# A change to a kernel

A Trainium2 kernel in Tile. Each change is traced through the code before it is run; then its result is given, and at the end why.

## The inputs

From the reference program:

~~~python
D_MODEL = 2048
BATCH = 1
SEQ = 256
DEPTH = 1
D_MIX = D_MODEL
RWKV_HEAD = 64
RWKV_WIDTH = D_MIX // 2
RWKV_HEADS = RWKV_WIDTH // RWKV_HEAD
DECAY_LORA = 64
AAA_LORA = 64
GATE_LORA = 160
GN_EPS = 64e-5
QK_NOPE = 128
QK_ROPE = 64
V_HEAD = 128
MLA_WIDTH = D_MIX - RWKV_WIDTH
MLA_HEADS = MLA_WIDTH // V_HEAD
Q_LORA = 512
KV_LORA = 512
ROPE_THETA = 10000.0
Q_BLOCK = 128
D_FF = 5632
CONV_W = 3
NORM_EPS = 1e-6
NEG_INF = -1e30
IN_SPLITS = (RWKV_WIDTH, RWKV_WIDTH, RWKV_WIDTH, DECAY_LORA, AAA_LORA, GATE_LORA,
             Q_LORA, KV_LORA, QK_ROPE)
D_IN = sum(IN_SPLITS)
RWKV_SHIFT_DIM = 3 * RWKV_WIDTH + DECAY_LORA + AAA_LORA + GATE_LORA
kernel_name = 'hybrid_rwkv7_mla_convglu'
~~~

The reference program's inputs, by name, type and shape:

~~~text
x: float32 [1, 256, 2048]
positions: int32 [1, 256]
attn_norm_g: float32 [1, 2048]
w_in: float32 [1, 2048, 4448]
rwkv_mu: float32 [1, 3360]
rwkv_w0: float32 [1, 1024]
rwkv_w2: float32 [1, 64, 1024]
rwkv_a0: float32 [1, 1024]
rwkv_a2: float32 [1, 64, 1024]
rwkv_g2: float32 [1, 160, 1024]
rwkv_k_k: float32 [1, 1024]
rwkv_k_a: float32 [1, 1024]
rwkv_r_k: float32 [1, 16, 64]
rwkv_gn_w: float32 [1, 1024]
rwkv_gn_b: float32 [1, 1024]
mla_q_norm_g: float32 [1, 512]
mla_w_uq: float32 [1, 512, 1536]
mla_kv_norm_g: float32 [1, 512]
mla_w_ukv: float32 [1, 512, 2048]
w_out: float32 [1, 2048, 2048]
ffn_norm_g: float32 [1, 2048]
ffn_w_gate: float32 [1, 2048, 5632]
ffn_w_up: float32 [1, 2048, 5632]
ffn_conv_w: float32 [1, 3, 5632]
ffn_conv_b: float32 [1, 5632]
ffn_w_down: float32 [1, 5632, 2048]
final_norm_g: float32 [2048]
~~~

## The kernel

This version passes the check below.

~~~python
import math
from contextlib import ExitStack
import numpy as np
import concourse.bass as bass
import concourse.tile as tile
from concourse import mybir
from concourse._compat import with_exitstack
F32 = mybir.dt.float32
F32R = mybir.dt.float32r
BF16 = mybir.dt.bfloat16
I32 = mybir.dt.int32
AF = mybir.ActivationFunctionType
ALU = mybir.AluOpType
AX = mybir.AxisListType
P = 128
T = 256
DM = 2048
KT = DM // P
F = 5632
NFT = F // P
NIN = 35
EPS = 1e-6
GN_EPS = 64e-5
EXPH = math.exp(-0.5)
SC = 192.0 ** -0.5
MAGIC = 12582912.0
VOFF = {}
_o = 0
for _n, _w in (("ag", 16), ("mu", 27), ("w0", 8), ("a0", 8), ("kk", 8), ("ka", 8), ("rk", 8),
               ("qg", 4), ("kvg", 4), ("fg", 16), ("c0", NFT), ("c1", NFT), ("c2", NFT), ("cb", NFT)):
    VOFF[_n] = _o
    _o += _w
NVEC = _o
C_ID, C_MK, C_CAUS, C_BLK, C_INVF, C_SGN, NCST = 0, 128, 256, 384, 386, 387, 388
def _two_pi_parts():
    from fractions import Fraction
    tp = Fraction(314159265358979323846264338327950288419716939937510, 10 ** 50) * 2
    out = []
    for lsb in (9, 21, 33):
        c = Fraction(int(tp * 2 ** lsb), 2 ** lsb)
        out.append(float(c))
        tp -= c
    c3r = Fraction(out[2]) + tp
    return out[0], out[1], out[2], float(c3r), float(tp)
@with_exitstack
def hybrid_layer(ctx: ExitStack, tc: tile.TileContext, a: dict, out: bass.AP):
    nc = tc.nc
    V, S, PE = nc.vector, nc.scalar, nc.tensor
    PSUM = bass.MemoryType.PSUM
    sb = ctx.enter_context(tc.tile_pool(name="sb", bufs=1))
    ps = ctx.enter_context(tc.tile_pool(name="ps", bufs=1, space=PSUM))
    dr = ctx.enter_context(tc.tile_pool(name="dr", bufs=1, space=bass.MemoryType.DRAM))
    uid = [0]
    def nm(s):
        uid[0] += 1
        return f"{s}{uid[0]}"
    NT2, NAT, NS4, NRAW, NHI, NLO, NMM, NCH, NT1 = 3, 2, 21, 3, 3, 3, 3, 3, 5
    def s4(dt=F32, n="s4"):
        return sb.tile([P, 1024], dt, tag="s4", name=nm(n), bufs=NS4)
    def sv(n):
        return sb.tile([P, 1024], F32, tag="sv", name=nm(n), bufs=3)
    def a8(n, dt=F32R):
        return sb.tile([P, 8, T], dt, tag="a8", name=nm(n), bufs=4)
    def hl4(n):
        return a8(n).rearrange("p (k s) t -> p k s t", s=2)
    def t1(n, w=T, dt=F32):
        return sb.tile([P, 260], dt, tag="t1", name=nm(n), bufs=NT1)[:, :w]
    def t2(n, w=T, dt=F32):
        return sb.tile([P, 384], dt, tag="t2", name=nm(n), bufs=NT2)[:, :w]
    def st(n, w):
        return sb.tile([P, 32], F32, tag="st", name=nm(n), bufs=8)[:, :w]
    def mm(n="mm"):
        return ps.tile([P, 512], F32, tag="mm", name=nm(n), bufs=NMM)
    def ch(n="ch"):
        return ps.tile([P, 512], F32, tag="ch", name=nm(n), bufs=NCH)
    def at(n="at"):
        return ps.tile([P, 512], F32, tag="at", name=nm(n), bufs=NAT)
    def con(shape, n, dt=F32):
        return sb.tile(shape, dt, name=n, bufs=1)
    pad = con([P, 8], "pad")
    nc.gpsimd.memset(pad, 0.0)
    xT = a["xT"]
    xs_ = [hl4("x") for _ in range(4)]
    pad2 = con([P, 8], "pad2")
    nc.gpsimd.memset(pad2, 0.0)
    vec = con([P, NVEC], "vec")
    cst = con([P, NCST], "cst")
    def vv(name, i, rows=slice(0, P)):
        return vec[rows, VOFF[name] + i:VOFF[name] + i + 1]
    ident = cst[:, C_ID:C_ID + P]
    gmask = cst[:, C_MK:C_MK + P]
    blk2 = cst[:, C_BLK:C_BLK + 2]
    nc.scalar.dma_start(vec, a["vec"])
    def piece(src, dst=None, eng=None):
        raw = sb.tile([P, 1024], F32, tag="raw", name=nm("raw"), bufs=NRAW)
        last_w[0] = nc.sync.dma_start(raw, src).ins
        if dst is None:
            hi = sb.tile([P, 1024], F32R, tag="hi", name=nm("hi"), bufs=NHI)
            lo = sb.tile([P, 1024], F32R, tag="lo", name=nm("lo"), bufs=NLO)
        else:
            hi, lo = (dst.rearrange("p k t -> p (k t)")[:, q * 1024:(q + 1) * 1024] for q in range(2))
        S.copy(hi, raw)
        sub = (eng or V).tensor_tensor(lo, raw, hi.bitcast(F32), ALU.subtract).ins
        if eng is None:
            last_lo[0] = sub
        return hi, lo
    def xsplit(g):
        raw = s4(n="xraw").rearrange("p (k t) -> p k t", k=4)
        nc.sync.dma_start(raw, xT[:, g * 4:(g + 1) * 4, :])
        for j in range(4):
            k = g * 4 + j
            h = xs_[g][:, j, 0, :]
            S.activation(h, raw[:, j, :], AF.Copy, scale=vv("ag", k))
            last_x[0] = V.scalar_tensor_tensor(xs_[g][:, j, 1, :], raw[:, j, :], vv("ag", k),
                                               h.bitcast(F32), ALU.mult, ALU.subtract).ins
        return raw
    last_w, last_lo, last_x = [None], [None], [None]
    pend = []
    def flush(every=False):
        now = [f for n, f in pend if n == 0 or every]
        pend[:] = [(n - 1, f) for n, f in pend if n > 0 and not every]
        for f in now:
            f()
    def prod_b(acc, pieces, act, kt0, n, first, last):
        hi, lo = pieces
        for j in range(n):
            PE.matmul(acc, hi[:, j * P:(j + 1) * P], act(kt0 + j), start=first and j == 0, stop=False,
                      skip_group_check=True)
        for j in range(n):
            PE.matmul(acc[:, :T], lo[:, j * P:(j + 1) * P], act(kt0 + j)[:, 0, :], start=False,
                      stop=last and j == n - 1, skip_group_check=True)
    def joined(dst, acc, scale, rows=slice(0, P)):
        S.copy(dst, acc[rows, T:])
        V.tensor_tensor(dst, acc[rows, :T], dst, ALU.add)
        V.tensor_tensor(dst, dst, scale[rows], ALU.mult)
    def prod_a(accs, pieces, act_hi, act_lo, kt0, n, first, last, tbs=(0, 1)):
        hi, lo = pieces
        for j in range(n):
            wh, wl = hi[:, j * 512:(j + 1) * 512], lo[:, j * 512:(j + 1) * 512]
            for tb in tbs:
                ah = act_hi(kt0 + j)[:, tb * P:(tb + 1) * P]
                al = act_lo(kt0 + j)[:, tb * P:(tb + 1) * P]
                PE.matmul(accs[tb], ah, wh, start=first and j == 0, stop=False)
                PE.matmul(accs[tb], ah, wl, start=False, stop=False)
                PE.matmul(accs[tb], al, wh, start=False, stop=last and j == n - 1)
    x_hl = lambda k: xs_[k // 4][:, k % 4, :, :]
    def in_tile(i, pf=mm):
        acc = pf()
        for h in range(2):
            eng = nc.gpsimd if h and 17 <= i < 25 else None
            prod_b(acc, piece(a["win"][i, h], eng=eng), x_hl, h * 8, 8, h == 0, h == 1)
        flush()
        return acc
    def rsqrt(src, scale, eps, w, eng=None, part=None):
        e = eng or nc.gpsimd
        m, y, t = st("rm", w), st("ry", w), st("rt", w)
        if part is None:
            e.tensor_scalar(m, src, 0.5 * scale, 0.5 * eps, ALU.mult, ALU.add)
        else:
            e.tensor_scalar(part, part, 0.5 * scale, 0.5 * eps, ALU.mult, ALU.add)
            e.tensor_scalar(m, src, 0.5 * scale, part, ALU.mult, ALU.add)
        e.tensor_scalar(y.bitcast(I32), m.bitcast(I32), -0.5, float(0x5f3759df - 2 ** 22 - 2 ** 31), ALU.mult, ALU.add)
        for _ in range(3):
            if e is V and w == 1:
                V.scalar_tensor_tensor(t, y, m, y, ALU.mult, ALU.mult)
            else:
                e.tensor_tensor(t, y, y, ALU.mult)
                e.tensor_tensor(t, t, m, ALU.mult)
            if e is V:
                V.scalar_tensor_tensor(y, t, -1.5, y, ALU.add, ALU.mult)
            else:
                e.tensor_scalar(t, t, -1.5, None, ALU.add)
                e.tensor_tensor(y, y, t, ALU.mult)
        return y
    def bcast(rs, dst, pf=ch, tf=t1):
        pb = pf("rsb")
        for tb in range(2):
            dg = tf("dg", P)
            V.tensor_scalar(dg, ident, rs[:, tb:tb + 1], None, ALU.mult)
            PE.matmul(pb[:, tb * P:(tb + 1) * P], ones, dg, start=True, stop=True)
        return V.tensor_copy(dst, pb[:, :T]).ins
    def sq_acc(pss, sq, first, last):
        for tb in range(2):
            PE.matmul(pss[tb][:, 0:2], sq[:, tb * P:(tb + 1) * P], ones[:, 0:2], start=first, stop=last)
    def sq_rs(pss, n):
        m = st("ssm", 2)
        for tb in range(2):
            V.tensor_copy(m[:, tb:tb + 1], pss[tb][:, 0:1])
        return rsqrt(m, 1.0 / n, EPS, 2)
    cosR = con([P, T], "cosR")
    sinR = con([P, T], "sinR")
    def rope_tables():
        rp = [t2("rp", 384) for _ in range(3)]
        wide = s4(n="rw")
        posi = s4(n="rposi")[:, 0:T]
        nc.gpsimd.dma_start(posi.bitcast(I32), a["pos"].broadcast_to([P, T]))
        c1, c2, c3, c3r, c4r = _two_pi_parts()
        tpi = 2.0 * math.pi
        ang, k0, kh, lo = (wide[:, i * T:(i + 1) * T] for i in range(4))
        w, sn, cn = (u[:, :T] for u in rp)
        with tc.issue_after(last_x[0]):
            V.tensor_copy(ang, posi.bitcast(I32))
        V.tensor_scalar(ang, ang, cst[:, C_INVF:C_INVF + 1], None, ALU.mult)
        def rnd(dst, src, scale):
            V.tensor_scalar(dst, src, scale, MAGIC, ALU.mult, ALU.add)
            V.tensor_scalar(dst, dst, MAGIC, None, ALU.subtract)
        def fms(k, c, x=ang, o=ang):
            V.scalar_tensor_tensor(o, k, -c, x, ALU.mult, ALU.add)
        e24, e12 = 2.0 ** 24, 2.0 ** 12
        rnd(k0, ang, 1.0 / (tpi * e24))
        fms(k0, c1 * e24)
        fms(k0, c2 * e24)
        rnd(kh, ang, 1.0 / (tpi * e12))
        fms(kh, c1 * e12)
        fms(kh, c2 * e12)
        fms(k0, c3 * e24)
        V.tensor_scalar(lo, kh, c3r * e12, None, ALU.mult)
        V.scalar_tensor_tensor(lo, k0, c4r * e24, lo, ALU.mult, ALU.add)
        V.tensor_tensor(w, ang, lo, ALU.subtract)
        rnd(w, w, 1.0 / tpi)
        fms(w, c1)
        fms(w, c2)
        V.tensor_tensor(ang, ang, lo, ALU.subtract)
        fms(w, c3r)
        V.tensor_scalar(ang, ang, 3.1415925, -3.1415925, ALU.min, ALU.max)
        S.activation(sinR, ang, AF.Sin, scale=cst[:, C_SGN:C_SGN + 1])
        S.activation(cn, ang, AF.Sin, scale=0.5)
        S.activation(cn, cn, AF.Square)
        V.tensor_scalar(cosR, cn, -2.0, 1.0, ALU.mult, ALU.add)
    def sigmoid_(t, rows=slice(0, P)):
        S.activation(t[rows], t[rows], AF.Tanh, scale=0.5)
        V.tensor_scalar(t[rows], t[rows], 0.5, 0.5, ALU.mult, ALU.add)
    ones = con([P, P], "ones")
    nc.gpsimd.memset(ones, 1.0)
    wps = at("wps")
    for _ in range(20):
        PE.matmul(wps[:, :P], ones, ones, start=True, stop=True)
    hb = [con([P, 260], f"hb{i}") for i in range(2)]
    for u in hb:
        nc.gpsimd.memset(u[:, 0:2], 0.0)
    hbn = [0]
    def hbuf():
        hbn[0] += 1
        return hb[hbn[0] % 2][:, 0:258]
    early = s4(n="early")
    cmask = early[:, 3 * T:4 * T]
    nc.gpsimd.memset(cmask, 1.0)
    nc.gpsimd.memset(cmask.rearrange("p (c t) -> p c t", t=64)[:, :, 0:1], 0.0)
    warm = st("warm", 2)
    S.activation(warm, ones[:, 0:2], AF.Sin)
    acc0 = [mm(), mm(), at()]
    pcs = {}
    wt0 = (0, 25, 26)
    ssx = st("ssx", 4)
    kacc = {}
    def sums(h):
        for tb in range(2):
            t, o = s4(n="xt"), h * 2 + tb
            nc.sync.dma_start(t, a["x"][tb * P:(tb + 1) * P, h * 1024:(h + 1) * 1024])
            S.activation(t, t, AF.Square, accum_out=ssx[:, o:o + 1])
    with tc.manual_schedule(engines={mybir.EngineType.SP}):
        for g in range(4):
            xsplit(g)
            if g == 0:
                nc.scalar.dma_start(cst, a["cst"])
            if g % 2 == 0:
                for i in range(2):
                    pcs[i, g // 2] = piece(a["win"][wt0[i], g // 2])
            for i in range(2):
                hl = tuple(u[:, (g % 2) * 512:(g % 2 + 1) * 512] for u in pcs[i, g // 2])
                prod_b(acc0[i], hl, x_hl, g * 4, 4, g == 0, g == 3)
        for h in range(2):
            prod_b(acc0[2], piece(a["win"][26, h]), x_hl, h * 8, 8, h == 0, h == 1)
        sums(0)
        kacc[0] = in_tile(1)
        dve0 = last_lo[0]
        sums(1)
        kacc[1] = in_tile(2, ch)
        rsB = sb.tile([P, T], F32, tag="rsB", name="rsB", bufs=1)
        V.tensor_tensor(ssx[:, 0:2], ssx[:, 0:2], ssx[:, 2:4], ALU.add)
        bcast(rsqrt(ssx[:, 0:2], 1.0 / DM, EPS, 2, V), rsB)
        kacc[2] = in_tile(3, ch)
        rope_tables()
        lora = s4(n="lora")
        nc.sync.dma_start(lora, a["lora"])
    om_mu = con([P, 27], "om_mu")
    nkk = con([P, 8], "nkk")
    hkk = con([P, 8], "hkk")
    hka = con([P, 8], "hka")
    om_ka = con([P, 8], "om_ka")
    hw0 = con([P, 16], "hw0")
    brk = con([P, 8, 2], "brk")
    with tc.issue_after(dve0):
        V.tensor_scalar(om_mu, vec[:, VOFF["mu"]:VOFF["mu"] + 27], -1.0, 1.0, ALU.mult, ALU.add)
        V.tensor_scalar(nkk, vec[:, VOFF["kk"]:VOFF["kk"] + 8], -1.0, None, ALU.mult)
        V.tensor_scalar(hkk, vec[:, VOFF["kk"]:VOFF["kk"] + 8], 0.5, None, ALU.mult)
        V.tensor_scalar(hka, vec[:, VOFF["ka"]:VOFF["ka"] + 8], 0.5, None, ALU.mult)
        V.tensor_scalar(om_ka, vec[:, VOFF["ka"]:VOFF["ka"] + 8], -0.5, 1.0, ALU.mult, ALU.add)
        V.tensor_scalar(hw0, vec[:, VOFF["w0"]:VOFF["w0"] + 16], 0.5, None, ALU.mult)
        V.tensor_tensor(brk, vec[:, VOFF["rk"]:VOFF["rk"] + 8].unsqueeze(2).broadcast_to([P, 8, 2]),
                        blk2.unsqueeze(1).broadcast_to([P, 8, 2]), ALU.mult)
    cmb = con([P, 3 * P], "cmb", BF16)
    nc.gpsimd.memset(cmb[:, P:2 * P], 0.0)
    idb = con([P, P], "idb", BF16)
    with tc.issue_after(dve0):
        for b in (0, 2):
            V.tensor_copy(cmb[:, b * P:(b + 1) * P], cst[:, C_CAUS:C_CAUS + P])
        V.tensor_copy(idb, ident)
    def shifted(acc, i, rows=slice(0, P), dst=None):
        h = hbuf()[:, 1:258]
        joined(h[rows, 1:257], acc, rsB, rows)
        o = t1("sh") if dst is None else dst
        S.activation(o[rows], h[rows, 1:257], AF.Copy, scale=om_mu[rows, i:i + 1])
        V.scalar_tensor_tensor(o[rows], h[rows, 0:256], vv("mu", i, rows), o[rows], ALU.mult, ALU.add)
        return o
    sg1 = con([P, T], "sg1")
    sg2 = con([P, T], "sg2")
    kpe = [con([P, T], f"kpe{h}") for h in range(2)]
    for h in range(2):
        nc.gpsimd.memset(kpe[h], 0.0)
    wa = shifted(acc0[0], 0, dst=early[:, 2 * T:3 * T])
    S.activation(wa[0:64], wa[0:64], AF.Tanh)
    shifted(acc0[1], 25, dst=sg1)
    sigmoid_(sg1)
    AR = [s4(n="AR").rearrange("p (g c s t) -> p g c s t", g=2, c=4, s=2) for _ in range(4)]
    BK = [s4(n="BK").rearrange("p (g c s t) -> p g c s t", g=2, c=4, s=2) for _ in range(4)]
    PC = con([P, 8, 4], "PC")
    def kv_(pp, g):
        return BK[pp][:, g, :, 0, :]
    def bv_(pp, g):
        return BK[pp][:, g, :, 1, :]
    def decay(pp):
        tw, ta, pi = (s4(n=u)[:, 0:2 * T] for u in ("tw", "ta", "pi"))
        pw, pa = ch("lw"), ch("la")
        for g in range(2):
            p = pp * 2 + g
            cs = slice(g * T, (g + 1) * T)
            for rows, dst in ((slice(0, 64), pw), (slice(64, 128), pa)):
                PE.matmul(dst[:, cs], lora[rows, p * P:(p + 1) * P], wa[rows], start=g == 0, stop=True,
                          skip_group_check=True)
        for g in range(2):
            p = pp * 2 + g
            cs = slice(g * T, (g + 1) * T)
            S.activation(tw[:, cs], pw[:, cs], AF.Tanh, bias=hw0[:, p:p + 1], scale=0.5)
            S.activation(ta[:, cs], pa[:, cs], AF.Tanh, bias=hw0[:, 8 + p:9 + p], scale=0.5)
        S.activation(tw, tw, AF.Copy, bias=0.5, scale=0.5)
        for g in range(2):
            cs = slice(g * T, (g + 1) * T)
            V.tensor_tensor_scan(tw[:, cs], cmask, tw[:, cs], 0.0, ALU.mult, ALU.add)
        S.activation(pi, tw, AF.Exp, scale=EXPH)
        S.activation(AR[pp][:, :, :, 1, :], tw.rearrange("p (g c t) -> p g c t", g=2, t=64), AF.Exp, scale=-EXPH)
        for g in range(2):
            p = pp * 2 + g
            cs = slice(g * T, (g + 1) * T)
            ta4, pi4 = (u[:, cs].rearrange("p (c t) -> p c t", c=4) for u in (ta, pi))
            V.scalar_tensor_tensor(bv_(pp, g), ta4, 1.0, pi4, ALU.add, ALU.mult)
            S.activation(ta[:, cs], ta[:, cs], AF.Identity, bias=om_ka[:, p:p + 1], scale=hka[:, p:p + 1])
            V.tensor_tensor(kv_(pp, g), ta4, pi4, ALU.mult)
        V.tensor_copy(PC[:, pp * 2:pp * 2 + 2, :], AR[pp][:, :, :, 1, 63])
    acc = acc0[2]
    kraw, ksw = early[:, 0:T], early[:, T:2 * T]
    joined(kraw[0:64], acc, rsB, slice(0, 64))
    shifted(acc, 26, rows=slice(64, 96), dst=sg2)
    sigmoid_(sg2, slice(64, 96))
    nc.gpsimd.dma_start(kraw[64:128], kraw[0:64])
    for j in range(4):
        nc.gpsimd.dma_start(ksw[j * 32:(j + 1) * 32], kraw[(j ^ 1) * 32 % 64:(j ^ 1) * 32 % 64 + 32])
    V.tensor_tensor(kraw, kraw, cosR, ALU.mult)
    V.tensor_tensor(ksw, ksw, sinR, ALU.mult)
    for h in range(2):
        hs = slice(h * 64, h * 64 + 64)
        V.tensor_tensor(kpe[h][hs], kraw[hs], ksw[hs], ALU.add)
    DP = (0, 0, 2, 4)
    ssP = ch("ssP")
    for p in range(8):
        pp, g = p // 2, p % 2
        for q in range(4):
            if DP[q] == p:
                decay(q)
        acc = kacc[p] if p in kacc else in_tile(1 + p)
        k = shifted(acc, 1 + p)
        kc = k.rearrange("p (c t) -> p c t", t=64)
        sq = t1("ksq")
        S.activation(sq, k, AF.Square, scale=vv("kk", p))
        def key_ss(p=p, sq=sq):
            for w in range(2):
                PE.matmul(ssP[:, w * 16 + p * 2:w * 16 + p * 2 + 2], sq[:, w * P:(w + 1) * P], blk2,
                          start=True, stop=True)
        pend.append((0, key_ss))
        V.scalar_tensor_tensor(AR[pp][:, g, :, 0, 1:64], kc[:, :, 1:64], nkk[:, p:p + 1],
                               AR[pp][:, g, :, 1, 0:63], ALU.mult, ALU.mult)
        V.tensor_scalar(AR[pp][:, g, :, 0, 0:1], kc[:, :, 0:1], nkk[:, p:p + 1], None, ALU.mult)
        V.tensor_tensor(kv_(pp, g), kc, kv_(pp, g), ALU.mult)
        V.scalar_tensor_tensor(bv_(pp, g), kc, hkk[:, p:p + 1], bv_(pp, g), ALU.mult, ALU.mult)
    mtok = con([P, 32], "mtok")
    Mp = con([P, 32], "Mp")
    def key_norms():
        mt0 = st("mt0", 32)
        for h in range(2):
            for r in range(2):
                V.tensor_scalar(mt0[h * 64:h * 64 + 64].rearrange("p (w r q) -> p w r q", w=2, r=2)[:, :, r, :],
                                ssP[r * 64:r * 64 + 64, 0:32].rearrange("p (w q h) -> p w q h", w=2, h=2)[:, :, :, h],
                                1e-24, None, ALU.max)
        V.reciprocal(mtok, mt0)
    def key_norms_p():
        pmt = ch("pmt")
        PE.transpose(pmt[0:32, 0:P], mtok, ident)
        for pb in range(4):
            V.tensor_copy(Mp[pb * 32:(pb + 1) * 32, :], pmt[0:32, pb * 32:(pb + 1) * 32])
    pend.append((0, key_norms))
    BKt = []
    G1 = [[] for _ in range(4)]
    dL = dr.tile([P, 32, 32], F32, name="dL")
    dLv = dL.rearrange("(h b c p) i t -> b c i h p t", h=2, b=2, c=4)
    boP = ch("boP")
    bon = con([64, 64], "bon")
    for p in range(8):
        pp, g = p // 2, p % 2
        acc = in_tile(9 + p)
        if p == 0:
            pend.append((0, key_norms_p))
        r = shifted(acc, 9 + p)
        rc = r.rearrange("p (c t) -> p c t", t=64)
        V.tensor_tensor(AR[pp][:, g, :, 1, :], rc, AR[pp][:, g, :, 1, :], ALU.mult)
        pr = t1("pr")
        V.tensor_tensor(pr.rearrange("p (c t) -> p c t", c=4), kv_(pp, g), AR[pp][:, g, :, 1, :], ALU.mult)
        def bonus(p=p, pr=pr):
            for w in range(2):
                PE.matmul(boP[:, w * 16 + p * 2:w * 16 + p * 2 + 2], pr[:, w * P:(w + 1) * P], brk[:, p, :],
                          start=True, stop=True)
        def gram(p=p, pp=pp):
            hf = p // 4
            e0 = (pp % 2) * 2
            for c in range(4):
                if pp % 2 == 0:
                    G1[c].append(s4(n="G1").rearrange("p (e t) -> p e t", e=8))
            for w in range(2):
                pg = [ch("pg") for _ in range(2)]
                for r in range(2):
                    for gg in range(2):
                        o = (r * 2 + gg) * P
                        for h in range(2):
                            hs = slice(h * 64, h * 64 + 64)
                            PE.matmul(pg[h][:, o:o + P], BK[pp][hs, gg, w * 2 + r, :, :],
                                      AR[pp][hs, gg, w * 2 + r, :, :], start=o == 0, stop=True,
                                      skip_group_check=True)
                for h in range(2):
                    for r in range(2):
                        V.tensor_tensor(G1[w * 2 + r][hf][:, h * 4 + e0:h * 4 + e0 + 2, :],
                                        pg[h][:, r * T:(r + 1) * T].rearrange("p (q t) -> p q t", q=2),
                                        gmask.unsqueeze(1).broadcast_to([P, 2, P]), ALU.mult)
            if pp % 2 == 1:
                for c in range(4):
                    for b in range(2):
                        r0 = 64 + b * 32
                        for h in range(2):
                            nc.sync.dma_start(dLv[b, c, :, h, hf * 4:hf * 4 + 4, :],
                                              G1[c][hf][r0:r0 + 32, h * 4:h * 4 + 4, b * 32:(b + 1) * 32])
            for c in range(3):
                if pp == 0:
                    BKt.append(s4(n="BKt").rearrange("p (a t) -> p a t", a=8))
                pt = ch("pt")
                for gg in range(2):
                    PE.transpose(pt[:, gg * P:(gg + 1) * P],
                                 BK[pp][:, gg, c, :, :].rearrange("p s t -> p (s t)"), ident)
                S.copy(BKt[c][:, pp * 2:pp * 2 + 2, :], pt[:, 0:T].rearrange("p (a t) -> p a t", a=2))
        pend.append((0, bonus))
        if g == 1:
            pend.append((0, gram))
    def bonus_rows():
        for r in range(2):
            V.tensor_copy(bon[:, r * 32:r * 32 + 32], boP[r * 64:r * 64 + 64, 0:32])
    pend.append((0, bonus_rows))
    TT = con([P, 32, 64], "TT")
    T11 = []
    Lps = []
    def solve_load():
        Lps.append(sv("Lp").rearrange("p (i t) -> p i t", i=32))
        nc.sync.dma_start(Lps[0], dL)
    def solve():
        Lp = Lps[0]
        Tq = sv("Tq").rearrange("p (s t) -> p s t", s=32)
        tm = t1("tm")
        nc.gpsimd.memset(Tq, 0.0)
        nc.gpsimd.memset(Tq.rearrange("p s t -> p (s t)")[:, 0:1024:33], 1.0)
        nc.gpsimd.memset(TT, 0.0)
        V.tensor_tensor(Lp, Lp, Mp.unsqueeze(1).broadcast_to([P, 32, 32]), ALU.mult)
        for i in range(31):
            n, m = i + 1, 31 - i
            tv = tm[:, 0:n * m].rearrange("p (s t) -> p s t", s=n)
            V.tensor_tensor(tv, Tq[:, 0:n, i:i + 1].broadcast_to([P, n, m]),
                            Lp[:, i:i + 1, i + 1:32].broadcast_to([P, n, m]), ALU.mult)
            V.tensor_tensor(Tq[:, 0:n, i + 1:32], Tq[:, 0:n, i + 1:32], tv, ALU.add)
        dT = dr.tile([P, 32, 32], F32, name="dT")
        nc.sync.dma_start(dT, Tq)
        tp = sv("tp").rearrange("p (s t) -> p s t", s=32)
        V.tensor_copy(tp, Tq.rearrange("p s t -> p t s"))
        dU = dr.tile([2, 32, 32, 32], F32, name="dU")
        for h in range(2):
            T11.append(sv("T11").rearrange("p (q s) -> p q s", q=32))
        for h in range(2):
            nc.sync.dma_start(dU[h], tp[h * 64:h * 64 + 32])
        for h in range(2):
            nc.sync.dma_start(T11[h][64:96], dU[h].rearrange("q s t -> s q t"))
        for h in range(2):
            for b in range(2):
                k0 = h * 64 + b * 32
                nc.sync.dma_start(TT[k0:k0 + 32, :, b * 32:(b + 1) * 32], dT[k0:k0 + 32].rearrange("q s t -> s q t"))
    pend.append((0, solve_load))
    pend.append((1, solve))
    UV = [s4(n="UV").rearrange("p (e t) -> p e t", e=8) for _ in range(4)]
    for c in range(4):
        nc.gpsimd.memset(UV[c][64:128], 0.0)
    for pp in range(4):
        vt = []
        for g in range(2):
            vt.append(shifted(in_tile(17 + pp * 2 + g), 17 + pp * 2 + g))
        pt = ch("pv")
        for g in range(2):
            for w in range(2):
                PE.transpose(pt[:, (g * 2 + w) * P:(g * 2 + w + 1) * P], vt[g][:, w * P:(w + 1) * P], ident)
        ptv = pt.rearrange("p (g w t) -> p g w t", g=2, w=2)
        for w in range(2):
            for r in range(2):
                S.copy(UV[w * 2 + r][0:64, pp * 2:pp * 2 + 2, :], ptv[r * 64:r * 64 + 64, :, w, :])
    RT = sv("RT").rearrange("p (q s) -> p q s", q=32)
    for qh in range(2):
        pr_ = ch("pR")
        for q in range(16):
            qq = qh * 16 + q
            for h in range(2):
                o0 = h * 64 + 32
                PE.matmul(pr_[o0:o0 + 32, q * 32:(q + 1) * 32], G1[qq // 8][qq % 8 // 4][64:96, h * 4 + qq % 4, 32:64],
                          T11[h][64:96, qq, :], start=True, stop=True, tile_position=(64, o0))
        for h in range(2):
            o0 = h * 64 + 32
            V.tensor_tensor(RT[o0:o0 + 32, qh * 16:(qh + 1) * 16, :],
                            pr_[o0:o0 + 32].rearrange("p (q s) -> p q s", q=16),
                            mtok[o0:o0 + 32, qh * 16:(qh + 1) * 16].unsqueeze(2).broadcast_to([32, 16, 32]), ALU.mult)
    for qh in range(2):
        pr_ = ch("pT")
        for h in range(2):
            r0, o0 = h * 64 + 32, h * 64
            for q in range(16):
                qq = qh * 16 + q
                PE.matmul(pr_[o0:o0 + 32, q * 32:(q + 1) * 32], RT[r0:r0 + 32, qq, :],
                          TT[r0:r0 + 32, qq, 32:64], start=True, stop=True, tile_position=(r0, o0))
        for h in range(2):
            o0 = h * 64
            V.tensor_copy(TT[o0:o0 + 32, qh * 16:(qh + 1) * 16, 32:64],
                          pr_[o0:o0 + 32].rearrange("p (q s) -> p q s", q=16))
    yt = [sv("yt") for _ in range(2)]
    ST = [con([P, 4, P], f"ST{hf}") for hf in range(2)]
    for hf in range(2):
        nc.gpsimd.memset(ST[hf], 0.0)
    XB = [sb.tile([P, 512], F32, tag="xs", name=nm("XB"), bufs=2).rearrange("p (a t) -> p a t", a=4) for _ in range(2)]
    for hf in range(2):
        nc.gpsimd.memset(XB[hf], 0.0)
    HS = (slice(0, 64), slice(64, 128))
    ylast = [None] * 4
    def chunk(c):
        w, r = c // 2, c % 2
        rs_ = HS[r]
        for hf in range(2):
            px = ch("px")
            py = ch("py")
            def pairs(dst, terms):
                for n, term in enumerate(terms):
                    for a_ in range(4):
                        p = hf * 4 + a_
                        for h in range(2):
                            lhsT, rhs = term(p, a_, h)
                            PE.matmul(dst[HS[h], a_ * 64:(a_ + 1) * 64], lhsT, rhs,
                                      start=n == 0 and a_ == 0, stop=True, skip_group_check=True)
            def state(s):
                return lambda p, a_, h: (AR[p // 2][:, p % 2, c, s, :], ST[hf][:, a_, HS[h]])
            def local(s):
                return lambda p, a_, h: (G1[c][hf][:, h * 4 + a_, s * 64:s * 64 + 64], UV[c][:, p, HS[h]])
            pairs(px, ([state(0)] if c > 0 else []) + [local(0)])
            for h in range(2):
                V.tensor_tensor(XB[hf][HS[h], :, HS[h]], px[HS[h], 0:256].rearrange("p (a v) -> p a v", a=4),
                                mtok[HS[h], c * 8 + hf * 4:c * 8 + hf * 4 + 4].unsqueeze(2).broadcast_to([64, 4, 64]),
                                ALU.mult)
            pu = px[:, 256:512]
            pairs(pu, [lambda p, a_, h: (TT[:, c * 8 + p, :], XB[hf][:, a_, HS[h]])])
            for h in range(2):
                (S.copy if h else V.tensor_copy)(UV[c][64:128, hf * 4:hf * 4 + 4, HS[h]],
                                                 pu[HS[h]].rearrange("p (a v) -> p a v", a=4))
            if c < 3:
                pS = ch("pS")
                pairs(pS, [lambda p, a_, h: (BKt[c][:, p, HS[h]], UV[c][:, p, HS[h]])])
            pairs(py, ([state(1)] if c > 0 else []) + [local(1)])
            if c < 3:
                for h in range(2):
                    hs = HS[h]
                    sv = ST[hf][hs, :, hs]
                    pSv = pS[hs, 0:256].rearrange("p (a v) -> p a v", a=4)
                    pcb = PC[hs, hf * 4:hf * 4 + 4, c:c + 1].broadcast_to([64, 4, 64])
                    if c > 0:
                        V.tensor_tensor(sv, pSv, sv, ALU.add)
                        V.tensor_tensor(sv, sv, pcb, ALU.mult)
                    else:
                        V.tensor_tensor(sv, pSv, pcb, ALU.mult)
            for h in range(2):
                yv = yt[w][rs_, hf * 512:(hf + 1) * 512].rearrange("p (a h v) -> p a h v", a=4, h=2)
                ylast[c] = S.copy(yv[:, :, h, :], py[HS[h], 0:256].rearrange("p (a v) -> p a v", a=4)).ins
    def group_norm(w):
        y = yt[w]
        y3 = y.rearrange("p (h v) -> p h v", h=16)
        mu = st("gmu", 16)
        V.tensor_reduce(mu, y3, AX.X, ALU.add)
        V.tensor_scalar(mu, mu, 1.0 / 64, None, ALU.mult)
        V.tensor_tensor(y3, y3, mu.unsqueeze(2).broadcast_to([P, 16, 64]), ALU.subtract)
        sq = sv("gsq")
        S.activation(sq, y, AF.Square)
        va = st("gva", 16)
        V.tensor_reduce(va, sq.rearrange("p (h v) -> p h v", h=16), AX.X, ALU.add)
        rv = rsqrt(va, 1.0 / 64, GN_EPS, 16)
        V.tensor_tensor(y3, y3, rv.unsqueeze(2).broadcast_to([P, 16, 64]), ALU.mult)
        V.tensor_tensor(y, y, gnwb[0], ALU.mult)
        V.tensor_tensor(y, y, gnwb[1], ALU.add)
        bq = bon.rearrange("p (r w a h) -> p r w a h", r=2, w=2, h=2)
        for r in range(2):
            V.tensor_tensor(sq[HS[r]].rearrange("p (a h v) -> p a h v", a=8, h=2),
                            UV[w * 2 + r][0:64].rearrange("p a (h v) -> p a h v", h=2),
                            bq[:, r, w, :, :].unsqueeze(3).broadcast_to([64, 8, 2, 64]), ALU.mult)
        V.tensor_tensor(y, y, sq, ALU.add)
        for j in range(2):
            pg = ch("pgate")
            cs = slice(j * 512, (j + 1) * 512)
            PE.matmul(pg, sg1[:, w * P:(w + 1) * P], g2a[:, cs], start=True, stop=False)
            PE.matmul(pg, sg2[64:96, w * P:(w + 1) * P], g2b[64:96, cs], start=False, stop=True)
            V.tensor_tensor(y[:, cs], y[:, cs], pg, ALU.mult)
        for j in range(2):
            pt = ch("pyT")
            for k in range(4):
                PE.transpose(pt[:, k * P:(k + 1) * P], y[:, (j * 4 + k) * P:(j * 4 + k + 1) * P], ident)
            hv = yhi[0][j][:, :, w * P:(w + 1) * P]
            pv = pt.rearrange("p (k t) -> p k t", k=4)
            S.copy(hv, pv)
            V.tensor_tensor(ylo[0][j][:, :, w * P:(w + 1) * P], pv, hv.bitcast(F32), ALU.subtract)
    for c in range(4):
        chunk(c)
    cl, rrs, rrB = [], [], []
    def latent(x, gname, post):
        c_ = [s4(F32R, "cl").rearrange("p (k s t) -> p k s t", k=2, s=2) for _ in range(2)]
        ssum = t2("css")
        for j in range(4):
            acc = in_tile(27 + x * 4 + j)
            cr = t2("cr")
            joined(cr, acc, rsB)
            if j == 0:
                S.activation(ssum, cr, AF.Square)
            else:
                sq = t2("csq")
                S.activation(sq, cr, AF.Square)
                V.tensor_tensor(ssum, ssum, sq, ALU.add)
            h_, l_ = (c_[j // 2][:, j % 2, q, :] for q in range(2))
            S.activation(h_, cr, AF.Copy, scale=vv(gname, j))
            V.scalar_tensor_tensor(l_, cr, vv(gname, j), h_.bitcast(F32), ALU.mult, ALU.subtract)
        pss = at("pss")
        for tb in range(2):
            PE.matmul(pss[:, tb * 2:tb * 2 + 2], ssum[:, tb * P:(tb + 1) * P], ones[:, 0:2], start=True, stop=True)
        m = st("ssm", 2)
        V.tensor_copy(m, pss[:, 0:4:2])
        rr = con([P, 2], f"rr{x}")
        V.tensor_scalar(rr, rsqrt(m, 1.0 / 512, EPS, 2), post, None, ALU.mult)
        rb = con([P, T], f"rrB{x}")
        bcast(rr, rb, at, t2)
        rrs.append(rr)
        rrB.append(rb)
        cl.append(c_)
    latent(0, "qg", SC)
    latent(1, "kvg", 1.0)
    flush(True)
    qr = s4(n="qr").rearrange("p (h t) -> p h t", h=4)
    qs = sv("qs").rearrange("p (h t) -> p h t", h=4)
    qn, kn = a8("qn", F32), a8("kn", F32)
    vm = [s4(n="vm") for _ in range(2)]
    def y_hl(t, half, k):
        return t[1][:, k, :] if half else t[0][k // 4][:, k % 4, :]
    def up_b(src, i, x, dsts):
        pcs = piece(src[i])
        for j in range(2):
            acc = mm()
            prod_b(acc, (pcs[0][:, j * 512:(j + 1) * 512], pcs[1][:, j * 512:(j + 1) * 512]),
                   lambda k: cl[x][k // 2][:, k % 2, :, :], 0, 4, True, True)
            joined(dsts[j], acc, rrB[x])
    for i in range(4, 6):
        up_b(a["wuq"], i, 0, [qr[:, (i - 4) * 2 + j, :] for j in range(2)])
    for j in range(4):
        nc.gpsimd.dma_start(qs[j * 32:(j + 1) * 32], qr[(j ^ 1) * 32:(j ^ 1) * 32 + 32])
    V.tensor_tensor(qr, qr, cosR.unsqueeze(1).broadcast_to([P, 4, T]), ALU.mult)
    V.tensor_tensor(qs, qs, sinR.unsqueeze(1).broadcast_to([P, 4, T]), ALU.mult)
    V.tensor_tensor(qr, qr, qs, ALU.add)
    g2a = s4(n="g2a")
    g2b = s4(n="g2b")
    gnwb = [s4(n=n) for n in ("gnw", "gnb")]
    with tc.issue_after(ylast[1]):
        for t, n in zip(gnwb, ("gnw", "gnb")):
            nc.scalar.dma_start(t, a[n].broadcast_to([P, 1024]))
        nc.scalar.dma_start(g2a, a["g2"][0:P])
        nc.scalar.dma_start(g2b[64:96], a["g2"][P:160])
    yhi = [[s4(F32R, "yhi").rearrange("p (k t) -> p k t", k=4) for _ in range(2)], a8("yhi")]
    ylo = [[s4(F32R, "ylo").rearrange("p (k t) -> p k t", k=4) for _ in range(2)], a8("ylo")]
    for cc in range(2):
        accs = [mm() for _ in range(2)]
        for i in range(2):
            prod_a(accs, piece(a["wuv"][cc, i]), lambda k: cl[1][k // 2][:, k % 2, 0, :],
                   lambda k: cl[1][k // 2][:, k % 2, 1, :],
                   i * 2, 2, i == 0, i == 1)
        for tb in range(2):
            S.activation(vm[tb][:, cc * 512:(cc + 1) * 512], accs[tb], AF.Copy, scale=rrs[1][:, tb:tb + 1])
    soft = {}
    def scores(h):
        psc = at("psc")
        pe_ = t2("pexp", 384)
        mx, sm = st("mx", 2), st("sm", 2)
        PE.matmul(psc[:, 0:3 * P], idb, cmb, start=True, stop=True)
        for qb in range(2):
            nk = (qb + 1) * P
            ks = slice(qb * P, qb * P + nk)
            qsl = slice(qb * P, (qb + 1) * P)
            PE.matmul(psc[:, ks], qn[:, h, qsl], kn[:, h, 0:nk], start=False, stop=True,
                      skip_group_check=True)
            PE.matmul(psc[:, ks], qr[:, h // 2, qsl], kpe[h % 2][:, 0:nk], start=False, stop=True,
                      skip_group_check=True)
        for qb in range(2):
            ks = slice(qb * P, qb * P + (qb + 1) * P)
            V.tensor_reduce(mx[:, qb:qb + 1], psc[:, ks], AX.X, ALU.max, negate=True)
            S.activation(pe_[:, ks], psc[:, ks], AF.Exp, bias=mx[:, qb:qb + 1], accum_out=sm[:, qb:qb + 1])
        V.reciprocal(sm, sm)
        for qb in range(2):
            ks = slice(qb * P, qb * P + (qb + 1) * P)
            V.tensor_scalar(pe_[:, ks], pe_[:, ks], sm[:, qb:qb + 1], None, ALU.mult)
        soft[h] = pe_
    def attend(h):
        pe_ = soft.pop(h)
        pT = sb.tile([P, 512], F32, tag="xs", name=nm("pT"), bufs=2)
        ptp = ch("ptp")
        for b in range(3):
            PE.transpose(ptp[:, b * P:(b + 1) * P], pe_[:, b * P:(b + 1) * P], ident)
        S.copy(pT[:, 0:3 * P], ptp[:, 0:3 * P])
        po = ch("po")[:, :T]
        PE.matmul(po, vm[0][:, h * P:(h + 1) * P], pT[:, 0:T], start=True, stop=False)
        PE.matmul(po[:, P:T], vm[1][:, h * P:(h + 1) * P], pT[:, T:T + P], start=False, stop=True)
        S.copy(yhi[1][:, h, :], po)
        V.tensor_tensor(ylo[1][:, h, :], po, yhi[1][:, h, :].bitcast(F32), ALU.subtract)
    for i in range(4):
        up_b(a["wuq"], i, 0, [qn[:, i * 2 + j, :] for j in range(2)])
        up_b(a["wuk"], i, 1, [kn[:, i * 2 + j, :] for j in range(2)])
    def heads(*hs):
        for h in hs:
            scores(h)
            if h > 0:
                attend(h - 1)
    group_norm(0)
    heads(0, 1)
    group_norm(1)
    heads(2, 3)
    x1 = []
    def load_x1(c):
        t = s4(n="x1").rearrange("p (b n) -> p b n", b=2)
        with tc.issue_after(last_w[0]):
            nc.sync.dma_start(t, a["x"][:, c * 512:(c + 1) * 512].rearrange("(b p) n -> p b n", p=P))
        x1.append(t)
    ssf = st("ssf", 8)
    for half in range(2):
        if half == 1:
            attend(7)
            zs = [hl4("z") for _ in range(4)]
        for c in range(4):
            accs = [mm() for _ in range(2)]
            for i in range(4):
                if half == 0 and i == 2:
                    load_x1(c)
                    heads(4 + c)
                prod_a(accs, piece(a["wout"][half, c, i]), lambda k: y_hl(yhi, half, k),
                       lambda k: y_hl(ylo, half, k), i * 2, 2, i == 0, i == 3)
            for tb in range(2):
                V.tensor_tensor(x1[c][:, tb, :], x1[c][:, tb, :], accs[tb], ALU.add)
            if half == 1:
                for tb in range(2):
                    scr = sb.tile([P, 512], F32, tag="xs", name=nm("scr"), bufs=2)
                    S.activation(scr, x1[c][:, tb, :], AF.Square, accum_out=ssf[:, tb * 4 + c:tb * 4 + c + 1])
                for j in range(2):
                    pt = ch("pxT").rearrange("p (k t) -> p k t", k=2)
                    for k in range(2):
                        for tb in range(2):
                            o = (j * 2 + k) * P
                            PE.transpose(pt[:, k, tb * P:(tb + 1) * P], x1[c][:, tb, o:o + P], ident)
                    for k in range(2):
                        kt = c * 4 + j * 2 + k
                        hv = zs[c][:, j * 2 + k, 0, :]
                        S.activation(hv, pt[:, k, :], AF.Copy, scale=vv("fg", kt))
                        V.scalar_tensor_tensor(zs[c][:, j * 2 + k, 1, :], pt[:, k, :], vv("fg", kt),
                                               hv.bitcast(F32), ALU.mult, ALU.subtract)
    ss2 = st("ss2f", 2)
    V.tensor_reduce(ss2, ssf.rearrange("p (b c) -> p b c", b=2), AX.X, ALU.add)
    rs2B = sb.tile([P, T], F32, tag="rsB", name="rs2B", bufs=1)
    bcast(rsqrt(ss2, 1.0 / DM, EPS, 2), rs2B)
    z_hl = lambda k: zs[k // 4][:, k % 4, :, :]
    fgb = [None, None]
    ssn = st("ssn", 8)
    def final(tb):
        part = st("part", 1)
        V.tensor_reduce(part, ssn[:, tb * 4:tb * 4 + 3], AX.X, ALU.add)
        rs3 = rsqrt(ssn[:, tb * 4 + 3:tb * 4 + 4], 1.0 / DM, EPS, 1, V, part)
        for c in (3, 0, 1, 2):
            xc = x1[c][:, tb, :]
            if c == 3:
                V.scalar_tensor_tensor(xc, xc, rs3, fgb[1][:, 512:1024], ALU.mult, ALU.mult)
            elif c == 1:
                V.tensor_scalar(xc, xc, rs3, None, ALU.mult)
            else:
                S.activation(xc, xc, AF.Copy, scale=rs3)
            nc.sync.dma_start(out[tb * P:(tb + 1) * P, c * 512:(c + 1) * 512], xc)
    f0 = 0
    for blk, nf in enumerate((24, 20)):
        hh = [s4(F32R, "hh").rearrange("p (k t) -> p k t", k=4) for _ in range(nf // 4)]
        hl = [s4(F32R, "hl").rearrange("p (k t) -> p k t", k=4) for _ in range(nf // 4)]
        for fi in range(nf):
            f = f0 + fi
            accs = []
            for gu in range(2):
                acc = mm()
                for h in range(2):
                    prod_b(acc, piece(a["wgu"][f, gu, h]), z_hl, h * 8, 8, h == 0, h == 1)
                accs.append(acc)
            gt = hbuf()
            joined(gt[:, 2:258], accs[0], rs2B)
            cv = t1("cv")
            S.activation(cv, gt[:, 2:258], AF.Identity, bias=vv("cb", f), scale=vv("c2", f))
            V.scalar_tensor_tensor(cv, gt[:, 1:257], vv("c1", f), cv, ALU.mult, ALU.add)
            V.scalar_tensor_tensor(cv, gt[:, 0:256], vv("c0", f), cv, ALU.mult, ALU.add)
            S.activation(cv, cv, AF.Silu)
            up = t1("up")
            joined(up, accs[1], rs2B)
            V.tensor_tensor(up, up, cv, ALU.mult)
            hv = hh[fi // 4][:, fi % 4, :]
            S.copy(hv, up)
            V.tensor_tensor(hl[fi // 4][:, fi % 4, :], up, hv.bitcast(F32), ALU.subtract)
        if blk == 1:
            for i in range(2):
                fgb[i] = s4(n="fgb")
                with tc.issue_after(last_w[0]):
                    nc.sync.dma_start(fgb[i], a["fng"][:, i * 1024:(i + 1) * 1024].broadcast_to([P, 1024]))
        h_hi = lambda k: hh[k // 4][:, k % 4, :]
        h_lo = lambda k: hl[k // 4][:, k % 4, :]
        n = nf // 2
        held = []
        for c in range(4):
            accs = [mm() for _ in range(2)]
            for i in range(n - (4 if blk == 1 and c == 3 else 0)):
                prod_a(accs, piece(a["wdn"][c, f0 // 2 + i]), h_hi, h_lo, i * 2, 2, i == 0, i == n - 1)
                if blk == 1 and i == 2:
                    q = n - 4 + c
                    held.append((q, piece(a["wdn"][3, f0 // 2 + q], a8("wt"))))
            for tb in range(2):
                if blk == 1 and c == 3:
                    for i, pc in held:
                        prod_a(accs, pc, h_hi, h_lo, i * 2, 2, False, i == n - 1, (tb,))
                xc = x1[c][:, tb, :]
                V.tensor_tensor(xc, xc, accs[tb], ALU.add)
                if blk == 0:
                    continue
                o = tb * 4 + c
                scr = sb.tile([P, 512], F32, tag="xs", name=nm("scr"), bufs=2)
                S.activation(scr, xc, AF.Square, accum_out=ssn[:, o:o + 1])
                if c < 3:
                    V.tensor_tensor(xc, xc, fgb[c // 2][:, (c % 2) * 512:(c % 2 + 1) * 512], ALU.mult)
                else:
                    final(tb)
        f0 += nf
def _consts():
    c = np.zeros((P, NCST), np.float32)
    c[:, C_ID:C_ID + P] = np.eye(P)
    i = np.arange(P)[:, None] % 64
    t = np.arange(64)[None, :]
    c[:, C_MK:C_MK + 64] = i < t
    c[:, C_MK + 64:C_MK + 128] = i <= t
    qq, kk = np.arange(P)[:, None], np.arange(P)[None, :]
    c[:, C_CAUS:C_CAUS + P] = np.where(qq >= kk, 0.0, -1e30)
    c[0:64, C_BLK] = 1.0
    c[64:128, C_BLK + 1] = 1.0
    inv = (10000.0 ** (-np.arange(32, dtype=np.float64) / 32)).astype(np.float32)
    c[:, C_INVF] = np.tile(inv, 4)
    c[:, C_SGN] = np.repeat([-1.0, 1.0, -1.0, 1.0], 32)
    return c
def pack(inp):
    f = {k: np.asarray(v) for k, v in inp.items()}
    o = {}
    x = f["x"][0]
    o["x"] = x
    o["xT"] = x.T.reshape(KT, P, T).transpose(1, 0, 2)
    w = f["w_in"][0]
    z = lambda *s: np.zeros(s, np.float32)
    R, K_, V_ = w[:, 0:1024], w[:, 1024:2048], w[:, 2048:3072]
    W_, A_, G_ = w[:, 3072:3136], w[:, 3136:3200], w[:, 3200:3360]
    CQ, CKV, KPE = w[:, 3360:3872], w[:, 3872:4384], w[:, 4384:4448]
    cols = np.concatenate([W_, A_, K_, R, V_, G_[:, :128], KPE, G_[:, 128:], z(DM, 32), CQ, CKV], 1)
    o["win"] = cols.reshape(2, 8, P, NIN, P).transpose(3, 0, 2, 1, 4).reshape(NIN, 2, P, 1024)
    mu = f["rwkv_mu"][0]
    mur = np.concatenate([mu[3072:3200], mu[1024:2048], mu[0:1024], mu[2048:3072], mu[3200:3328],
                          z(64), mu[3328:3360], z(32)])
    vec = [f["attn_norm_g"][0], mur, f["rwkv_w0"][0], f["rwkv_a0"][0], f["rwkv_k_k"][0], f["rwkv_k_a"][0],
           f["rwkv_r_k"][0].reshape(-1), f["mla_q_norm_g"][0], f["mla_kv_norm_g"][0], f["ffn_norm_g"][0],
           f["ffn_conv_w"][0, 0], f["ffn_conv_w"][0, 1], f["ffn_conv_w"][0, 2], f["ffn_conv_b"][0]]
    o["vec"] = np.concatenate(vec).reshape(NVEC, P).T
    o["lora"] = np.concatenate([f["rwkv_w2"][0], f["rwkv_a2"][0]], 0)
    o["g2"] = f["rwkv_g2"][0]
    o["gnw"], o["gnb"] = f["rwkv_gn_w"], f["rwkv_gn_b"]
    o["pos"] = f["positions"].astype(np.int32).reshape(1, T)
    def btiles(m):
        n = m.shape[1] // P
        return m.reshape(4, P, n // 2, 2, P).transpose(2, 1, 3, 0, 4).reshape(n // 2, P, 1024)
    uq = f["mla_w_uq"][0].reshape(512, 8, 192)
    o["wuq"] = btiles(np.concatenate([uq[:, :, :128].reshape(512, 1024), uq[:, :, 128:].reshape(512, 512)], 1))
    ukv = f["mla_w_ukv"][0].reshape(512, 8, 256)
    o["wuk"] = btiles(ukv[:, :, :128].reshape(512, 1024))
    def atiles(m):
        k, n = m.shape[0] // P, m.shape[1] // 512
        return m.reshape(k // 2, 2, P, n, 512).transpose(3, 0, 2, 1, 4).reshape(n, k // 2, P, 1024)
    o["wuv"] = atiles(ukv[:, :, 128:].reshape(512, 1024))
    o["wout"] = np.stack([atiles(f["w_out"][0][i * 1024:(i + 1) * 1024]) for i in range(2)])
    gu = np.stack([f["ffn_w_gate"][0], f["ffn_w_up"][0]])
    o["wgu"] = gu.reshape(2, 2, 8, P, NFT, P).transpose(4, 0, 1, 3, 2, 5).reshape(NFT, 2, 2, P, 1024)
    o["wdn"] = atiles(f["ffn_w_down"][0])
    o["fng"] = f["final_norm_g"][None]
    o["cst"] = _consts()
    return {k: np.ascontiguousarray(v) for k, v in o.items()}
def kernel(**inputs):
    import concourse.bacc as bacc
    from concourse.bass_utils import run_bass_kernel_spmd
    nc = bacc.Bacc("TRN2", target_bir_lowering=False, num_devices=1)
    arrays, aps = {}, {}
    for name, arr in pack(inputs).items():
        arrays[f"in_{name}"] = arr
        aps[name] = nc.dram_tensor(f"in_{name}", arr.shape, mybir.dt.from_np(arr.dtype), kind="ExternalInput").ap()
    out = nc.dram_tensor("out_0", (T, DM), F32, kind="ExternalOutput").ap()
    with tile.TileContext(nc, schedule_with_timeline_sim=True) as tc:
        hybrid_layer(tc, aps, out)
    r = run_bass_kernel_spmd(nc, [arrays], core_ids=[0])
    return r.results[0]["out_0"].reshape(1, T, DM)
~~~

## The check

Each version is built for the chip and then run in the instruction-level simulator with its race detector on. The run must end, and the outputs must be finite and agree with the reference within bounds. A version can fail by a data race, a semaphore race, a deadlock, NaN or inf, wrong values, a read of memory that it has not written, or a refusal by the build. The simulator fills memory that was never written with NaN and refuses most reads of bytes that still belong to an earlier tile. Tile gives a tile its slot at its first write; tiles of one tag take their slots in the order in which the code first writes them, while other ready work may be reordered; a deadlock over slots is found when the kernel is built. The race detector takes semaphore waits and drains, with what follows from them, as order. Queue order serves between TensorE's matmuls and transposes, except in the row-tile case below; on another engine it does not order a compute instruction's write after an earlier compute instruction's read, whatever the distance. It also counts as data races, when nothing orders them, two engines on one PSUM bank and 32-partition quadrant, reads included; two matmuls from different row tiles of one tiling mode into one bank and quadrant; and two Pool instructions in which different Q7 cores both read or both write the same 16 partitions, the cores being counted from each operand's start partition. A wait on an engine's compute instruction covers its earlier compute instructions. Most reads of SBUF or PSUM bytes last written under another tensor's name are refused, padding included.

## Change 1, to the kernel above

~~~diff
--- before.py
+++ after.py
@@ -129,10 +129,21 @@
         for j in range(n):
             PE.matmul(acc[:, :T], lo[:, j * P:(j + 1) * P], act(kt0 + j)[:, 0, :], start=False,
                       stop=last and j == n - 1, skip_group_check=True)
-    def joined(dst, acc, scale, rows=slice(0, P)):
-        S.copy(dst, acc[rows, T:])
-        V.tensor_tensor(dst, acc[rows, :T], dst, ALU.add)
-        V.tensor_tensor(dst, dst, scale[rows], ALU.mult)
+    def prod_c(acc, pieces, act, kt0, n, first, last):
+        hi, lo = pieces
+        for j in range(n):
+            for s in range(2):
+                PE.matmul(acc[:, :T], hi[:, j * P:(j + 1) * P], act(kt0 + j)[:, s, :],
+                          start=first and j == 0 and s == 0, stop=False)
+        for j in range(n):
+            PE.matmul(acc[:, :T], lo[:, j * P:(j + 1) * P], act(kt0 + j)[:, 0, :], start=False,
+                      stop=last and j == n - 1)
+    def joined(dst, acc, scale):
+        S.copy(dst, acc[:, T:])
+        V.tensor_tensor(dst, acc[:, :T], dst, ALU.add)
+        V.tensor_tensor(dst, dst, scale, ALU.mult)
+    def scaled(dst, acc, scale, rows=slice(0, P)):
+        V.tensor_tensor(dst, acc[rows, :T], scale[rows], ALU.mult)
     def prod_a(accs, pieces, act_hi, act_lo, kt0, n, first, last, tbs=(0, 1)):
         hi, lo = pieces
         for j in range(n):
@@ -148,7 +159,7 @@
         acc = pf()
         for h in range(2):
             eng = nc.gpsimd if h and 17 <= i < 25 else None
-            prod_b(acc, piece(a["win"][i, h], eng=eng), x_hl, h * 8, 8, h == 0, h == 1)
+            prod_c(acc, piece(a["win"][i, h], eng=eng), x_hl, h * 8, 8, h == 0, h == 1)
         flush()
         return acc
     def rsqrt(src, scale, eps, w, eng=None, part=None):
@@ -268,17 +279,17 @@
                     pcs[i, g // 2] = piece(a["win"][wt0[i], g // 2])
             for i in range(2):
                 hl = tuple(u[:, (g % 2) * 512:(g % 2 + 1) * 512] for u in pcs[i, g // 2])
-                prod_b(acc0[i], hl, x_hl, g * 4, 4, g == 0, g == 3)
+                prod_c(acc0[i], hl, x_hl, g * 4, 4, g == 0, g == 3)
         for h in range(2):
-            prod_b(acc0[2], piece(a["win"][26, h]), x_hl, h * 8, 8, h == 0, h == 1)
+            prod_c(acc0[2], piece(a["win"][26, h]), x_hl, h * 8, 8, h == 0, h == 1)
         sums(0)
         kacc[0] = in_tile(1)
         dve0 = last_lo[0]
         sums(1)
         kacc[1] = in_tile(2, ch)
         rsB = sb.tile([P, T], F32, tag="rsB", name="rsB", bufs=1)
-        V.tensor_tensor(ssx[:, 0:2], ssx[:, 0:2], ssx[:, 2:4], ALU.add)
-        bcast(rsqrt(ssx[:, 0:2], 1.0 / DM, EPS, 2, V), rsB)
+        nc.gpsimd.tensor_tensor(ssx[:, 0:2], ssx[:, 0:2], ssx[:, 2:4], ALU.add)
+        bcast(rsqrt(ssx[:, 0:2], 1.0 / DM, EPS, 2), rsB)
         kacc[2] = in_tile(3, ch)
         rope_tables()
         lora = s4(n="lora")
@@ -306,9 +317,13 @@
         for b in (0, 2):
             V.tensor_copy(cmb[:, b * P:(b + 1) * P], cst[:, C_CAUS:C_CAUS + P])
         V.tensor_copy(idb, ident)
+    cmask = t1("cmask")
+    nc.gpsimd.memset(cmask, 1.0)
+    nc.gpsimd.memset(cmask.rearrange("p (c t) -> p c t", t=64)[:, :, 0:1], 0.0)
     def shifted(acc, i, rows=slice(0, P), dst=None):
-        h = hbuf()[:, 1:258]
-        joined(h[rows, 1:257], acc, rsB, rows)
+        h = t1("h", 257)
+        nc.gpsimd.memset(h[rows, 0:1], 0.0)
+        scaled(h[rows, 1:257], acc, rsB, rows)
         o = t1("sh") if dst is None else dst
         S.activation(o[rows], h[rows, 1:257], AF.Copy, scale=om_mu[rows, i:i + 1])
         V.scalar_tensor_tensor(o[rows], h[rows, 0:256], vv("mu", i, rows), o[rows], ALU.mult, ALU.add)
@@ -358,8 +373,8 @@
             V.tensor_tensor(kv_(pp, g), ta4, pi4, ALU.mult)
         V.tensor_copy(PC[:, pp * 2:pp * 2 + 2, :], AR[pp][:, :, :, 1, 63])
     acc = acc0[2]
-    kraw, ksw = early[:, 0:T], early[:, T:2 * T]
-    joined(kraw[0:64], acc, rsB, slice(0, 64))
+    kraw, ksw = t1("kraw"), t1("ksw")
+    scaled(kraw[0:64], acc, rsB, slice(0, 64))
     shifted(acc, 26, rows=slice(64, 96), dst=sg2)
     sigmoid_(sg2, slice(64, 96))
     nc.gpsimd.dma_start(kraw[64:128], kraw[0:64])
@@ -515,14 +530,16 @@
         vt = []
         for g in range(2):
             vt.append(shifted(in_tile(17 + pp * 2 + g), 17 + pp * 2 + g))
-        pt = ch("pv")
-        for g in range(2):
+        def values(pp=pp, vt=vt):
+            pt = ch("pv")
+            for g in range(2):
+                for w in range(2):
+                    PE.transpose(pt[:, (g * 2 + w) * P:(g * 2 + w + 1) * P], vt[g][:, w * P:(w + 1) * P], ident)
+            ptv = pt.rearrange("p (g w t) -> p g w t", g=2, w=2)
             for w in range(2):
-                PE.transpose(pt[:, (g * 2 + w) * P:(g * 2 + w + 1) * P], vt[g][:, w * P:(w + 1) * P], ident)
-        ptv = pt.rearrange("p (g w t) -> p g w t", g=2, w=2)
-        for w in range(2):
-            for r in range(2):
-                S.copy(UV[w * 2 + r][0:64, pp * 2:pp * 2 + 2, :], ptv[r * 64:r * 64 + 64, :, w, :])
+                for r in range(2):
+                    S.copy(UV[w * 2 + r][0:64, pp * 2:pp * 2 + 2, :], ptv[r * 64:r * 64 + 64, :, w, :])
+        pend.append((0, values))
     RT = sv("RT").rearrange("p (q s) -> p q s", q=32)
     for qh in range(2):
         pr_ = ch("pR")
@@ -648,7 +665,7 @@
         for j in range(4):
             acc = in_tile(27 + x * 4 + j)
             cr = t2("cr")
-            joined(cr, acc, rsB)
+            scaled(cr, acc, rsB)
             if j == 0:
                 S.activation(ssum, cr, AF.Square)
             else:
@@ -683,9 +700,9 @@
         pcs = piece(src[i])
         for j in range(2):
             acc = mm()
-            prod_b(acc, (pcs[0][:, j * 512:(j + 1) * 512], pcs[1][:, j * 512:(j + 1) * 512]),
+            prod_c(acc, (pcs[0][:, j * 512:(j + 1) * 512], pcs[1][:, j * 512:(j + 1) * 512]),
                    lambda k: cl[x][k // 2][:, k % 2, :, :], 0, 4, True, True)
-            joined(dsts[j], acc, rrB[x])
+            scaled(dsts[j], acc, rrB[x])
     for i in range(4, 6):
         up_b(a["wuq"], i, 0, [qr[:, (i - 4) * 2 + j, :] for j in range(2)])
     for j in range(4):
~~~

### Trace

1. Hunks in order.
- `prod_c` added: three matmuls per k-tile into `acc[:, :T]`, no `skip_group_check`. `joined` loses `rows`. `scaled` added: one Vector multiply out of PSUM.
- `in_tile`, the three opening accumulators and `up_b` move from `prod_b` to `prod_c`.
- The `ssx` sum and its `rsqrt` move from Vector to Pool.
- `cmask` becomes a `t1` tile with two Pool memsets. The old memsets into `early` stay.
- `shifted` takes `h` from tag `t1` (257 wide), with a Pool memset of column 0, in place of `hbuf()`.
- `kraw` and `ksw` become `t1` tiles.
- Value transposes and the `UV` copies go into `values`, queued by `pend.append((0, values))`.
- `latent` and `up_b` use `scaled`.

2. Does `prod_c` give the same sum in a legal group? `x_hl(k)` is `[P, 2, T]`, so `act(kt0 + j)[:, s, :]` is `[P, 256]`, one half of a 2 KiB bank. First trip: j=0, s=0 has `start=True`. All later matmuls hit the same 256 columns with the bits set, so they add. The last, `lo` with j=n-1 and `last`, stops. For `acc0[i]` the start falls at g=0 and the stop at g=3, and the two interleaved groups sit in different tiles, so in different banks. The Trainium skill's PSUM page states that `first_mm` clears only its own bank, so neither clears the other. The sum hi·xh + hi·xl + lo·xh is what `joined` used to form.

3. Remaining callers of `joined`: `joined(gt[:, 2:258], accs[0], rs2B)` and `joined(up, accs[1], rs2B)`, neither with `rows`. Both take `prod_b` accumulators, whose columns T: are written. Signature and data agree.

4. Pool `rsqrt`: `ssx` and the `st` tiles are in SBUF, and the Pool branch uses `tensor_scalar` and `tensor_tensor` only. Each operand covers all 128 partitions, so every core reads what it wrote. `bcast` then reads the result on Vector, for which Tile makes the wait.

5. Is `h` fully written? Column 0 by `nc.gpsimd.memset(h[rows, 0:1], 0.0)`, columns 1..256 by `scaled`. The reads are 1:257 and 0:256 on the same rows. 257 fits in the 260 columns. For rows 64:96 all accesses start at 64. `hbuf` is left for the FFN, whose columns 0:2 are zeroed at the start. Complete.

6. Which `cmask` does `decay` read? The name is rebound before `decay` is called, so it is the `t1` tile, all 256 columns of it set. `early` still has `wa` in 2T:3T, and its columns 0:2T are now neither written nor read.

7. Can five `t1` slots lock up? `cmask` lives until `decay(3)` at p=4. `key_ss` of p=0,1,2 is held in `pend` until `in_tile(4)`, because `kacc` supplies those three. At p=2 the live tiles are cmask, ksq0, ksq1, h2, sh2: five. ksq2 takes the slot of h2, which is free once sh2 is written. At p=3 `flush()` issues the three `key_ss` before the next `h`.
The tighter place is p=0: `decay(0)` wants two `ch` slots (`pw`, `pa`) while kacc[1] and kacc[2] hold two of three. kacc[1] is freed by `scaled` into h1. The tag order is h0, sh0, ksq0, h1. Live then: cmask, sh0, ksq0, h1, which is four; kraw and ksw depend on `acc0[2]`, rsB, their DMAs and the rope tables, so they release. `pa` then gets its bank. No cycle shows.

8. R loop and solve: `pr` is held until the next `flush()`, so h, sh, pr and one old pr make four. In the V loop, `flush()` of `in_tile(17)` runs bonus, gram, bonus_rows, solve_load; that of `in_tile(18)` runs `solve` with `tm`. Live: sh17, tm, h18, sh18. `values(0)` is issued in `in_tile(19)` before h19 is written. Slots suffice.

9. When does each `values` run? `pend.append((0, values))` follows the second `in_tile` of its pp.
- pp=0: queued after `in_tile(18)`, run by `flush()` in `in_tile(19)`.
- pp=1: run in `in_tile(21)`; pp=2: run in `in_tile(23)`.
- pp=3: queued after `in_tile(24)`. Which call flushes next? The RT block, the TT block, `yt`, `ST`, `XB` and `for c in range(4): chunk(c)` contain no `in_tile` and no `flush`. The next is `in_tile(27 + x * 4 + j)` inside `latent(0, ...)`, which stands after the chunk loop.

10. Who needs the bytes of pp=3 before that? `values(3)` writes `UV[w * 2 + r][0:64, 6:8, :]`. In chunk 0, hf=1, a_=2, p=6, `local(0)` gives `UV[c][:, p, HS[h]]`, all 128 partitions of entry 6, as the moving operand for `px`. The only earlier writer of UV outside `values` is `nc.gpsimd.memset(UV[c][64:128], 0.0)`, which covers the upper rows; the copy `UV[c][64:128, ...]` is upper rows too. So rows 0:64 of entries 6 and 7 have no writer before this matmul.

11. Could reordering save it? Tile derives dependencies from the order in which instructions are traced. The matmul is traced first, so the later `S.copy` in `values(3)` becomes a write after its read, and is held behind it. The fault does not depend on the schedule.

12. What lies in those bytes? Tiles of tag `s4` first written before UV: xraw 4, early 1, xt 4, rope 2, lora 1, AR 4, BK 4, decay 12, G1 8, BKt 3, that is 43 for 21 slots. UV thus lands on reused slots, whose rows 0:64 carry data of an earlier s4 tile. The simulator refuses such a read.

13. Rest: `scaled` in `latent` and `up_b` reads only `acc[:, :T]`, all of it written by `prod_c`. The `cr` tile is written once before its reads.

14. Weighing: the accumulation and the slot counts hold. The deferred `values(3)` comes after all four chunks, so chunk 0 should read UV rows 0:64, entries 6 and 7, with no write under that name, on every schedule. The forecast is a refused read of stale or unwritten bytes.

Verdict before the run: it reads memory that it has not written, or goes out of bounds (chance of passing: 3 in 100).

### Result

The version read memory that it had not written, or went out of bounds.

~~~text
RuntimeError: Attempt to read data for sbuf tensor UV280_1918 (id: 259) accessed memory that's potentially conflicting with
  - xt44_405 (line 59, id: 53)
~~~

## Trying a fix

Steps 9 to 12 found this fault. values(3) stays in pend past chunk(0), which reads UV rows 0:64, entries 6 and 7; UV280_1918 is likely UV[0]. The message's xt44_405 is an earlier s4 tile, whose bytes that slot still held. A repair must flush before the chunks.

~~~diff
--- before.py
+++ after.py
@@ -541,4 +541,5 @@
                     S.copy(UV[w * 2 + r][0:64, pp * 2:pp * 2 + 2, :], ptv[r * 64:r * 64 + 64, :, w, :])
         pend.append((0, values))
+    flush()
     RT = sv("RT").rearrange("p (q s) -> p q s", q=32)
     for qh in range(2):
~~~

At the new flush(), pend holds only values(3), since solve ran in in_tile(18). Its four copies are then traced before every chunk read, and pv precedes pR in tag ch, as in the passing kernel. No tile is added, and the earlier values stay deferred. What remains is a fault after chunk 0 that the refusal hid, such as wrong values from the joined sums. None shows in the code. Chance of passing: 88 in 100.

The patched version passed the check.

The run confirms that draining the last value set before the chunks is enough; it was not run on a chip. The patch cures the fault. It gives up the whole deferral of the pp=3 set, which is now traced right after the value loop's last trip; the other three sets stay deferred. A flush just before `for c in range(4): chunk(c)` would also precede the readers, but was not tried. Nor must a repair be a flush, as the try says: a direct call of `values` in the last trip would also trace the copies before the readers. The check passed the hunks together, which proves none of them alone.

## Why change 1 failed

The deciding rule, from the check's description, is that most reads of SBUF or PSUM bytes last written under another tensor's name are refused. Before the change, the transposes and the `UV` copies stood in line in the value loop, so each set was traced before any chunk. On a chip the matmul would consume stale numbers and give wrong values; this follows from the code, not run.

The trace in hindsight. The forecast before the first run was right, by the real cause. Steps 9 and 10 decided it, and both hold. Step 12 recounts to 4+1+4+2+1+4+4+12+8+3 = 43 `s4` tiles for 21 slots, and the named `xt` tile agrees with its stale-slot reading. Later slot users such as `tw` write only columns 0:512, so old `xt` data can remain in columns 768:1024, where entries 6 and 7 lie. Step 7 leaves out that `decay(1)` also runs at p=0, since `DP = (0, 0, 2, 4)`; the build got through, which settles the slot doubts of steps 7 and 8 for this version. The patched version showed no second fault.

To carry over. When in-line work is moved to a queue that only certain calls drain, find the drain that serves each queued piece, above all that of the loop's last trip, and check that it is traced before the first reader of what that piece writes.
